# A change to a kernel

A Trainium2 kernel in raw Bass. Each change is traced through the code before it is run; then its result is given, and at the end why.

## The inputs

From the reference program:

~~~python
D_MODEL = 2048
BATCH = 1
SEQ = 512
DEPTH = 2
GRID_W = 64
HEAD_DIM = 128
A_HEADS = 8
A_KV_HEADS = 2
B_HEADS = 4
B_Q_LORA = 512
B_KV_LORA = 256
B_NOPE = 128
B_ROPE = 64
B_V = 128
C_HEADS = 4
WIN_ROWS = 8
WIN_COLS = 16
D_MIX = A_HEADS * HEAD_DIM + B_HEADS * B_V + C_HEADS * HEAD_DIM
Q_BLOCK = 128
ROPE_THETA = 10000.0
NORM_EPS = 1e-6
IN_SPLITS = (
    A_HEADS * HEAD_DIM,
    A_KV_HEADS * HEAD_DIM,
    A_KV_HEADS * HEAD_DIM,
    A_HEADS * HEAD_DIM,
    B_Q_LORA,
    B_KV_LORA,
    B_ROPE,
    B_HEADS * B_V,
    C_HEADS * HEAD_DIM,
    C_HEADS * HEAD_DIM,
    C_HEADS * HEAD_DIM,
    C_HEADS * HEAD_DIM,
)
D_IN = sum(IN_SPLITS)
D_MIX_2 = D_MODEL
EPS = 1e-6
SWA_HEAD_DIM = 64
SWA_HEADS = D_MIX_2 // 2 // SWA_HEAD_DIM
SWA_KV_HEADS = 4
SWA_GROUP = SWA_HEADS // SWA_KV_HEADS
SWA_WIDTH = SWA_HEADS * SWA_HEAD_DIM
SWA_KV_WIDTH = SWA_KV_HEADS * SWA_HEAD_DIM
WINDOW = 128
ROT_DIM = SWA_HEAD_DIM // 4
ROPE_THETA_2 = 500000.0
SG_GROUPS = 8
def setup_inputs(seed=0):
    out = dict(first_inputs(seed))
    for name, value in second_inputs(seed + 1).items():
        if name != "x":
            out[name + "_2"] = value
    return out
def setup_inputs(seed=0):
    import zlib
    import numpy as np
    out = dict(_drawn_inputs(seed))
    spreads = {}
    factors = {'b_mod_2': 4.894,
     'g_post_2': 4.7,
     'swa_sinks_2': 37.338,
     'sg_b_2': 4.845,
     'sg_ln_g_2': 8.0,
     'sg_ln_b_2': 47.18,
     'gla_b_gate_2': 6.691,
     'gla_norm_g_2': 5.774}
    for name, (base, spread) in spreads.items():
        noise = np.random.default_rng([zlib.crc32(name.encode()), seed]).standard_normal(out[name].shape)
        drawn = base * np.exp(spread * noise) if base else spread * noise
        out[name] = __import__('jax').numpy.asarray(drawn.astype(out[name].dtype))
    for name, factor in factors.items():
        out[name] = (out[name] * factor).astype(out[name].dtype)
    return out
~~~

## The kernel

This version passes the check below. Parts that the changes do not touch are left out, as marked.

~~~python
from contextlib import ExitStack
import numpy as np
import concourse.bass as bass
from concourse import mybir
F32 = mybir.dt.float32
F32R = mybir.dt.float32r
I32 = mybir.dt.int32
ALU = mybir.AluOpType
ACT = mybir.ActivationFunctionType
AX = mybir.AxisListType
P = 128
SEQ = 512
TT = SEQ // P
DM = 2048
KC = DM // P
PW = 512
ND = KC // 2
RS, RH = 2, 4
NOUT = DM // PW
NIN, NIN2 = 12, 11
NINS = NIN, NIN2
NP, NP2 = NIN + NOUT, NIN2 + NOUT
EPS = 1e-6
HD = 128
A_H, A_KV, B_H, C_H = 8, 2, 4, 4
B_Q, B_KV, B_NOPE, B_ROPE, B_V = 512, 256, 128, 64, 128
GRID_W = 64
DIN1 = 5952
# ... lines 29 to 35 stand in the diff
RPB_R, RPB_C = 15, 31
RPB_P = 2 * GRID_W - 1
GM = 14
MASKED = -1e30
S_H, S_KV, S_D, ROT = 16, 4, 64, 16
S_SC = S_D ** -0.5
SG_G, SG_C = 8, 64
G_H, G_DK, G_DV, G_RANK, CHUNK = 4, 64, 128, 16, 64
PAIRS = S_H // 2 * TT
LEVELS = 6
CUM, TAIL = LEVELS, LEVELS + 1
# ... lines 47 to 49 left out
    def __init__(self, sem, per, credit=0):
        self.sem, self.per, self.credit = sem, per, credit
        self.made = 0
    def at(self, blk, l, n):
        return l * self.per[blk] + (self.credit + n + (2 * self.per[0] if blk else 0))
    def next(self):
        self.made += 1
        return self.sem
    def now(self, blk, l):
        return self.at(blk, l, self.made)
def tables():
# ... lines 61 to 77 left out
    mask = np.where(near, 0.0, MASKED).astype(np.float32)
    return axial(HD), axial(B_ROPE), np.concatenate([mask, mask], 0)
def tables_2():
# ... lines 81 to 90 left out
    for n in range(LEVELS):
        half = CHUNK >> (n + 1)
# ... lines 93 to 101 left out
def build(nc, io, only_first=False):
    with ExitStack() as ctx:
# ... lines 104 to 120 left out
        late = sb("late", [P, 2 * KC * SEQ], at=ht_at)
        Y = sb("Y", [P, TT, DM])
# ... lines 123 to 139 left out
        ss = sb("ss", [P, 64])
# ... lines 141 to 162 left out
        PP, ZQ, ZT, ZK, ZV = 0, 4096, 8192, 10240, 12288
        def view(first, *shape, of=zone):
            size = int(np.prod(shape))
            names = "abcd"[:len(shape)]
            v = of[:, first:first + size]
            if len(shape) == 1:
                return v
            return v.rearrange(f"p ({' '.join(names)}) -> p {' '.join(names)}",
                               **{n: s for n, s in zip(names, shape)})
# ... lines 172 to 176 left out
        bank = [ctx.enter_context(nc.psum_tensor(f"bank{i}", [P, 512], F32)) for i in range(8)]
        LIN, JOB, OUTB, SCORE, TURN = bank[0:4], bank[0:2], bank[2:4], bank[4:6], bank[6:8]
        PAST = [bank[0:2], bank[6:8]]
        LEVEL = [bank[4:6], bank[0:2]]
        XP = bank[4:8]
        PAIR_SCORE, PAIR_TURN, PAIR_OUT, PAIR_JOB = [bank[2:4], bank[4:6]], bank[6], [bank[7], bank[1]], bank[0]
        MSUM = bank[7]
        rpb_dram = nc.dram_tensor("rpb_pad", (2 * C_H * RPB_R, RPB_P), F32, kind="Internal").ap()
# ... lines 185 to 188 left out
        def sem(name):
            return ctx.enter_context(nc.semaphore(name))
        def count(name, per1, per2=None, credit=0):
            return Count(sem(name), (per1, per1 if per2 is None else per2), credit)
# ... lines 193 to 221 left out
        prep = count("prep", 15, 18, credit=TT)
# ... lines 223 to 228 left out
        S_READY, SG_READY, LA_READY, QC_READY, Y_READY = 8, 9, 10, 11, 13
# ... lines 230 to 242 left out
        soft_act = count("soft_act", 0, 2)
        ajob_done = count("ajob_done", 0, 17)
        ajob_ev = count("ajob_ev", 0, 17, credit=2)
        ge_done = count("ge_done", 0, 2 + 2 * LEVELS)
        gt_done = count("gt_done", 0, 28)
# ... lines 248 to 257 stand in the diff
        mod_landed = [count(f"mod_landed{s}", 16 * NIN * KC // 2, 0) for s in range(2)]
        mod_used = count("mod_used", NIN * KC, 0, credit=2)
        mod_sum = count("mod_sum", NIN, 0, credit=1)
        mod_ev = count("mod_ev", NIN, 0, credit=1)
        mod_row = count("mod_row", 16 * NIN, 0, credit=1)
        dve_link = count("dve_link", DVE_LINKS1, DVE_LINKS2)
        aside = {}
        def apart(eng):
            if eng not in aside:
                aside[eng] = sem(f"aside{len(aside)}")
            eng.sem_inc(aside[eng], 1)
# ... lines 269 to 287 left out
        def tok(t):
            return slice(t * P, (t + 1) * P)
# ... lines 290 to 301 left out
        def turn_job(srcs, width, dst, scale=1.0):
            return ("turn", srcs, width, dst, scale)
        def mm_job(groups, n, dst, scale=1.0):
# ... lines 305 to 337 left out
        SINK = 2 * P
# ... lines 339 to 345 left out
        u_g, v_g = view(ZQ, TT, PW), view(ZQ + 2048, TT, PW)
# ... lines 347 to 349 left out
        qk_g, vv_g = view(ZV, TT, 2, G_H * G_DK), view(ZK, TT, G_H * G_DV)
        gate_w, gate_b, gla_g = view(PP + 3136, 256), view(PP + 3392, 256), view(PP + 3648, G_DV)
        gsum, gmasks = view(ZT, LEVELS + 2, P), view(ZT + 1024, LEVELS + 2, P)
        cgT = view(0, SEQ, of=late)
        lg, la = view(512, TT * 256, of=late), view(1536, TT, 256, of=late)
        soft = view(2560, TT * 256, of=late)
        eg = view(3584, 2, 2, 256, of=late)
        qke = late[:, 4608:6656].rearrange(
# ... lines 358 to 369 stand in the diff
                          (cgw_lo[:, k, :], act_hi[:, k, :]))], SEQ, cgT[0:G_RANK, :])
        JOBS_QC = [turn_job([qc_g[:, 2 * pr + i, tok(hp)] for i in range(2) for hp in range(2)], P,
                            qcT[:, 2 * pr:2 * pr + 2, :, :].rearrange("p t h n -> p (t h n)")) for pr in range(2)]
        @block.sync
        def _(sp):
            def double(blk, l, p, j, w, col, width=PW):
                sp.wait_ge(lo_done.sem, lo_done.at(blk, l, p * ND + j + 1 - RS))
                apart(sp)
                src = w[bass.ds(l, 1), 2 * j * P:(2 * j + 2) * P, bass.ds(col, width)]
                sp.dma_start(stage[:, j % RS, :, 0:width], src.rearrange("o (a p) n -> p (o a) n", p=P))\
# ... lines 380 to 383 left out
            def out_panel(blk, l, p, w, first=0, last=ND):
                for j in range(first, last):
                    double(blk, l, p, j, w, (p - NINS[blk]) * PW)
            def spread(dst, src, landed):
                sp.dma_start(dst, src.broadcast_to([P, src.shape[-1]])).then_inc(landed.sem, 16)
            sp.dma_start(rows[0:KC, :], io["c_2"].rearrange("o (k p) -> (o k) p", p=P)).then_inc(boot_dma, 16)
            for t in range(TT):
                sp.dma_start(Y[:, t, :], x_in[:, t, :]).then_inc(boot_x[t], 16)
            sp.wait_ge(boot_pe, 1)
            with sp.Fori(0, 2) as l:
# ... lines 394 to 415 left out
                for n, name in enumerate(("a_q_norm", "a_k_norm")):
                    src = io[name][bass.ds(l, 1), :]
                    sp.dma_start(view(PP + 2560 + n * HD, HD), src.broadcast_to([P, HD])).then_inc(a_in.sem, 16)
# ... lines 419 to 451 left out
            def rows_in(first, src):
                n = src.shape[-1] // P
                sp.dma_start(rows[first:first + n, :], src.rearrange("o (k p) -> (o k) p", p=P)).then_inc(small_in.sem, 16)
            with sp.Fori(0, 2) as l:
# ... lines 456 to 478 left out
                apart(sp)
# ... lines 480 to 485 left out
                with sp.Fori(8, 11) as p:
                    for j in range(ND):
                        double(1, l, p, j, io["w_in_2"], (p - 7) * PW + SU0)
                sp.wait_ge(prep.sem, prep.at(1, l, SG_READY + 1))
                apart(sp)
# ... lines 491 to 497 stand in the diff
                spread(view(ZK, DM), io["g_post_2"][one, :], gain_in)
                out_panel(1, l, NIN2, io["w_out_2"], LEAD)
                sp.wait_ge(x_saved.sem, x_saved.at(1, l, 16 * TT))
                apart(sp)
                sp.dma_start(xs, x_dram).then_inc(end_in.sem, 16)
                with sp.Fori(NIN2 + 1, NP2) as p:
                    out_panel(1, l, p, io["w_out_2"])
            sp.wait_ge(x_saved.sem, x_saved.at(1, 2, 16 * TT))
            apart(sp)
        @block.tensor
        def _(pe):
            def panel(blk, l, p, width=PW, src=None, n0=0, row=None):
                if src is not None:
                    for k in range(4):
                        turns(blk, l, n0, k, src)
                for j in range(ND):
                    pe.wait_ge(lo_done.sem, lo_done.at(blk, l, p * ND + j + 1))
                    for a in range(2):
                        k = 2 * j + a
                        hi_w, lo_w = whi[:, j % RH, a, 0:width], wlo[:, j % RH, a, 0:width]
                        if src is not None:
                            pe.wait_ge(xp_free.sem, xp_free.at(blk, l, n0 + k + 1))
                            if k + 4 < KC:
                                turns(blk, l, n0, k + 4, src)
                        for t in range(TT):
# ... lines 523 to 525 left out
                            hi_x, lo_x = act_hi[:, k, tok(t)], act_lo[:, k, tok(t)]
                            pe.matmul(out, hi_x, lo_w, start=(k == 0), stop=False)
                            pe.matmul(out, hi_x, hi_w, start=False, stop=False)
                            mm = pe.matmul(out, lo_x, hi_w, start=False, stop=(k == KC - 1))
                            if k == KC - 1:
                                mm.then_inc(lin_done.sem, 1)
                    if j < ND - 1:
                        mm.then_inc(w_used.sem, 1)
# ... lines 534 to 539 stand in the diff
                for t in range(TT):
                    tr = pe.transpose(XP[k % 4][:, tok(t)], src[:, t, tok(k)], ident[:, :])
                tr.then_inc(xp_done.sem, 1)
            def job(blk, l, n, jb):
                kind, parts, width, dst, scale = jb
                pe.wait_ge(job_ev.sem, job_ev.at(blk, l, n + 1 - 2))
                apart(pe)
                if kind == "turn":
                    for t, src in enumerate(parts):
                        mm = pe.transpose(JOB[n % 2][0:width, t * src.shape[0]:(t + 1) * src.shape[0]], src,
                                          ident[0:src.shape[0], 0:src.shape[0]])
                else:
                    for r, (lhs, rhs) in enumerate(parts):
                        mm = pe.matmul(JOB[n % 2][0:lhs.shape[-1], 0:width], lhs, rhs, start=(r == 0), stop=(r == len(parts) - 1))
                mm.then_inc(job_done.sem, 1)
            def score(blk, l, br, i):
# ... lines 556 to 558 left out
                for r, (lhs, rhs) in enumerate(parts):
                    mm = pe.matmul(SCORE[u % 2][:, 0:P * len(range(TT))], lhs, rhs, start=(r == 0),
                                   stop=(r == len(parts) - 1))
                mm.then_inc(score_done.sem, 1)
            def turn(blk, l, br, i):
# ... lines 564 to 566 left out
                for kt in range(len(range(TT))):
                    mm = pe.transpose(TURN[u % 2][:, tok(kt)], probs[:, u % 4, tok(kt)], ident[:, :])
                mm.then_inc(turn_done.sem, 1)
            def pv(blk, l, br, i):
# ... lines 571 to 574 left out
                for n, kt in enumerate(tiles):
                    mm = pe.matmul(OUTB[u % 2][:, 0:HD], probsT[:, u % 4, tok(n)], br["v"](i // 4, kt),
                                   start=(n == 0), stop=(n == len(tiles) - 1))
                mm.then_inc(pv_done.sem, 1)
# ... lines 579 to 680 left out
            def pair_turn(l, i):
# ... lines 682 to 684 left out
                for e in range(2):
                    for x in range(nk):
                        c = SINK - (nk - x) * P
                        mm = pe.transpose(PAIR_TURN[:, tok(e * nk + x)], probs_p[:, i % 3, e, c:c + P], ident[:, :])
                mm.then_inc(turn_done.sem, 1)
            def pair_pv(l, i):
# ... lines 691 to 693 left out
                for e, h in enumerate(pair_heads(i // 4)):
                    v = (S_KV + h // 4) * S_D
                    c = e * S_D
                    for x, kt in enumerate(ks):
                        mm = pe.matmul(PAIR_OUT[i % 2][:, c:c + S_D], probsT_p[:, i % 4, tok(e * len(ks) + x)], kv_s[:, kt, v:v + S_D],
                                       start=(x == 0), stop=(x == len(ks) - 1))
                mm.then_inc(pv_done.sem, 1)
            def swa(l):
                for n in range(J_KT, J_QT + 1):
                    pair_job(l, n)
                for i in range(PAIRS + 3):
                    if i % 4 == 0 and i < PAIRS:
                        hp = i // 4
# ... lines 707 to 716 left out
            def ajob(l, n, parts):
                pe.wait_ge(ajob_ev.sem, ajob_ev.at(1, l, n + 1 - 2))
                for lhs, rhs, c, w in parts:
                    mm = pe.matmul(OUTB[n % 2][:, c:c + w], lhs, rhs, start=True, stop=True)
                mm.then_inc(ajob_done.sem, 1)
            def decay_sums(l, n, level, pr):
                ajob(l, n, [(gsum[:, level, :], la[:, 2 * pr + i, :], i * 256, 256) for i in range(2)])
            def level_turns(l, g, level, t):
# ... lines 725 to 727 left out
                if level < LEVELS:
                    pe.wait_ge(ge_done.sem, ge_done.at(1, l, 2 + (s // (LEVELS + 1)) * LEVELS + level + 1))
                for w in range(2):
                    for hp in range(2):
                        src = qk_g[:, t, w, tok(hp)] if level == LEVELS else qke[:, s % 2, t % 2, w, tok(hp)]
                        mm = pe.transpose(TURN[g % 2][:, tok(2 * w + hp)], src, ident[:, :])
                mm.then_inc(gt_done.sem, 1)
            def level_scores(l, g):
# ... lines 736 to 738 left out
                if g >= 2:
                    pe.wait_ge(gm_done.sem, gm_done.at(1, l, g + 1 - 2))
                for hp in range(2):
                    for e in range(2):
                        half = slice(e * G_DK, (e + 1) * G_DK)
                        mm = pe.matmul(LEVEL[g % 2][e][:, tok(hp)], qkT[half, g % 2, 2 + hp, :], qkT[half, g % 2, hp, :],
                                       start=True, stop=True)
                mm.then_inc(gs_done.sem, 1)
            def gla(l):
# ... lines 748 to 752 left out
                for pr in range(2):
                    pe.wait_ge(job_ev.sem, job_ev.at(1, l, n + 1 + pr + 1 - 2))
                    for i in range(2):
                        mm = pe.matmul(JOB[(n + 1 + pr) % 2][:, i * 256:(i + 1) * 256], cgT[0:G_RANK, tok(2 * pr + i)],
                                       gate_w[0:G_RANK, :], start=True, stop=True)
                    mm.then_inc(job_done.sem, 1)
                pe.wait_ge(gla_in.sem, gla_in.at(1, l, 32))
                pe.wait_ge(prep.sem, prep.at(1, l, LA_READY + 1))
# ... lines 761 to 764 left out
                for pr in range(2):
                    pe.wait_ge(prep.sem, prep.at(1, l, QC_READY + pr + 1))
                    job(1, l, 20 + pr, JOBS_QC[pr])
                pe.wait_ge(ge_done.sem, ge_done.at(1, l, 2))
                for c in range(7):
                    t, half = c // 2, slice(c % 2 * CHUNK, (c % 2 + 1) * CHUNK)
                    pe.wait_ge(job_ev.sem, job_ev.at(1, l, 22 + c + 1 - 2))
                    apart(pe)
                    for hp in range(2):
                        for e in range(2):
                            h = 2 * hp + e
                            mm = pe.matmul(JOB[c % 2][e * G_DK:(e + 1) * G_DK, tok(hp)],
                                           kt_g[half, t, h * G_DK:(h + 1) * G_DK], vv_g[half, t, tok(h)],
                                           start=True, stop=True)
                    mm.then_inc(job_done.sem, 1)
                order = [(pr, level, i) for pr in range(2) for level in range(LEVELS + 1) for i in range(2)]
                decay_sums(l, 5, 0, 0)
                decay_sums(l, 6, 1, 0)
                for g in range(len(order) + 1):
                    if g < len(order):
                        pr, level, i = order[g]
                        level_turns(l, g, level, 2 * pr + i)
                        if i == 1:
                            k = pr * LEVELS + level + 2
                            if level < LEVELS and k < 2 * LEVELS:
# ... lines 790 to 811 stand in the diff
                job(1, l, 0, turn_job([rows[0:88, :]], P, None))
                pe.wait_ge(job_ev.sem, job_ev.at(1, l, 1))
                panel(1, l, 0, src=xs)
                apart(pe)
                with pe.Fori(1, 7) as p:
                    panel(1, l, p)
                banks_free(l, 7, 1)
                pe.wait_ge(prep.sem, prep.at(1, l, S_READY + 1))
                swa(l)
                apart(pe)
                with pe.Fori(7, 11) as p:
                    panel(1, l, p)
                banks_free(l, NIN2, 1)
                pe.wait_ge(gla_in.sem, gla_in.at(1, l, 32))
                pe.wait_ge(prep.sem, prep.at(1, l, SG_READY + 1))
                for n in range(2):
                    job(1, l, 11 + n, turn_job([sg_wt[:, 4 * n + i, :] for i in range(4)], P, None))
                for n in range(4):
                    pe.wait_ge(job_ev.sem, job_ev.at(1, l, max(13, 13 + n + 1 - 2)))
                    for i in range(2):
                        g = 2 * n + i
                        mm = pe.matmul(JOB[(13 + n) % 2][:, i * 256:(i + 1) * 256], sg_wT[:, g, :],
# ... lines 834 to 840 stand in the diff
                    panel(1, l, p)
        @block.scalar
        def _(act):
            def split_hi(blk, l, p, j, width=PW):
                act.wait_ge(w_landed[j % RS].sem, w_landed[j % RS].at(blk, l, 16 * (p * (ND // RS) + j // RS + 1)))
                used, n = ring_free(p, j)
                act.wait_ge(used.sem, used.at(blk, l, n))
                act.activation(whi[:, j % RH, :, 0:width], stage[:, j % RS, :, 0:width], ACT.Copy)\
                   .then_inc(hi_done.sem, 1)
            def panel(blk, l, p, take, width=PW, after=True, next_width=PW, between=None, turned=None, row=None):
                if turned:
                    for k in range(2 * LEAD):
                        turned(k)
# ... lines 854 to 867 left out
            def take_copy(dst, width=PW, blk=0):
                def go(l, p):
                    for t in (0, 2):
                        act.wait_ge(lin_done.sem, lin_done.at(blk, l, p * TT + t + 1))
                        act.activation(dst(t, p), LIN[t][:, 0:width], ACT.Copy).then_inc(lin_free[t].sem, 1)
# ... lines 873 to 890 left out
            def mod_row_out(l, p):
                act.wait_ge(mod_sum.sem, mod_sum.at(0, l, p + 1))
                act.wait_ge(mod_row.sem, mod_row.at(0, l, 16 * p))
                act.activation(mrow[:, :], MSUM[0:1, :], ACT.Copy).then_inc(mod_ev.sem, 1)
# ... lines 895 to 898 left out
            def square_sums(blk, l):
                for t in range(TT):
                    act.wait_ge(prep.sem, prep.at(blk, l, t + 1 - TT))
                    if blk == 0:
                        act.wait_ge(boot_x[t], 16)
                    act.dma_start(x_dram[:, t, :], Y[:, t, :]).then_inc(x_saved.sem, 16)
                    act.activation(xs[:, t, :], Y[:, t, :], ACT.Square, accum_out=ss[:, t:t + 1])\
                       .then_inc(sq_done.sem, 1)
            def turned_hi(blk, l, n0, scale):
                def go(k):
                    act.wait_ge(xp_done.sem, xp_done.at(blk, l, n0 + k + 1))
                    s = scale if isinstance(scale, float) else scale[:, k:k + 1]
                    act.activation(act_hi[:, k, :], XP[k % 4][:, :], ACT.Copy, scale=s).then_inc(xp_hi.sem, 1)
                return go
# ... lines 913 to 944 left out
            def pair_exp(l, i):
                w = P * len(keys_of(i % 4))
                act.wait_ge(turn_done.sem, turn_done.at(1, l, i + 1 - 3))
                for e in range(2):
                    act.wait_ge(max_done.sem, max_done.at(1, l, 2 * i + e + 1))
                    ins = act.activation(probs_p[:, i % 3, e, SINK - w:SINK + 1], PAIR_SCORE[i % 2][e][:, SINK - w:SINK + 1],
# ... lines 951 to 964 left out
            def out_panel(blk, l, p, after, turned=None, row=None):
                panel(blk, l, p, None, after=after, turned=turned, row=row)
                for t in range(TT):
                    act.wait_ge(sq_done.sem, sq_done.at(blk, l, TT + (p - NINS[blk]) * TT + t - 1))
                    act.wait_ge(lin_done.sem, lin_done.at(blk, l, p * TT + t + 1))
                    act.activation((mprod, junk)[t % 2][:, :], LIN[t][:, :], ACT.Square,
                                   accum_out=ss[:, bass.ds(TT + t * NOUT + p - NINS[blk], 1)]).then_inc(sq_done.sem, 1)
# ... lines 972 to 1011 left out
            def gelu_between(l):
                def go(j):
# ... lines 1014 to 1020 left out
                    if j % 2 == 0:
                        act.activation(gelu_tmp, x.rearrange("p t n -> p (t n)"), ACT.Square).then_inc(gelu_act.sem, 1)
# ... lines 1023 to 1025 left out
            def take_decays(l, n, dst):
                act.wait_ge(ajob_done.sem, ajob_done.at(1, l, n + 1))
                act.activation(dst, OUTB[n % 2][:, 0:512], ACT.Exp).then_inc(ajob_ev.sem, 1)
            def gla(l):
# ... lines 1030 to 1033 left out
                for n in range(4):
                    if n >= 2:
                        act.wait_ge(prep.sem, prep.at(1, l, QC_READY + n + 1 - 2))
                    take_decays(l, n, eg[:, n % 2, :, :].rearrange("p t n -> p (t n)"))
                act.wait_ge(ajob_done.sem, ajob_done.at(1, l, 5))
                act.activation(decay[:, :, :].rearrange("p h c -> p (h c)"), OUTB[0][:, 0:16], ACT.Exp).then_inc(ajob_ev.sem, 1)
# ... lines 1040 to 1044 left out
                for g in range(4 * (LEVELS + 1)):
# ... lines 1046 to 1050 left out
                    pr, level, i = g // (2 * LEVELS + 2), g // 2 % (LEVELS + 1), g % 2
# ... lines 1052 to 1054 left out
            with act.Fori(0, 2) as l:
# ... lines 1056 to 1058 left out
                act.wait_ge(prep.sem, prep.at(1, l, XS_READY + 1))
                panel(1, l, 0, take_queries(0), turned=turned_mod(l))
                panel(1, l, 1, take_queries(1), between=sines(l))
                panel(1, l, 2, take_copy(lambda t, p: kv_s[:, t, :], blk=1))
                with act.Fori(3, 7) as p:
# ... lines 1064 to 1066 left out
                with act.Fori(7, 9) as p:
                    panel(1, l, p, take_copy(lambda t, p: zone[:, bass.ds(ZQ + (p - 7) * 2048 + t * PW, PW)], blk=1))
                panel(1, l, 9, take_copy(lambda t, p: view(ZV, TT, PW)[:, t, :], blk=1), between=gelu_between(l))
                def cg_high(j):
                    if j == 3:
                        act.wait_ge(cg_in.sem, cg_in.at(1, l, 16))
# ... lines 1073 to 1079 stand in the diff
            for t in range(TT):
                act.wait_ge(prep.sem, prep.at(1, 2, t + 1 - TT))
                act.dma_start(x_dram[:, t, :], Y[:, t, :]).then_inc(x_saved.sem, 16)
        @block.vector
        def _(dve):
# ... lines 1085 to 1091 left out
            def mod_pair(l, q, i):
                for k in (2 * i, 2 * i + 1):
# ... lines 1094 to 1100 left out
                    else:
                        dve.wait_ge(mod_used.sem, mod_used.at(0, l, m))
                        apart(dve)
                        dve.scalar_tensor_tensor(out=macc[:, :], in0=wmod[:, k % 2, :], scalar=csil[:, k:k + 1],
                                                 in1=macc[:, :], op0=ALU.mult, op1=ALU.add).then_inc(mod_used.sem, 1)
# ... lines 1106 to 1125 left out
            def take_copy(dst, width=PW, blk=0):
                def go(l, p):
                    for t in (1, 3):
                        dve.wait_ge(lin_done.sem, lin_done.at(blk, l, p * TT + t + 1))
                        dve.tensor_copy(dst(t, p), LIN[t][:, 0:width]).then_inc(lin_free[t].sem, 1)
# ... lines 1131 to 1187 left out
            def take_job(blk, l, n, jb):
                kind, parts, width, dst, scale = jb
# ... lines 1190 to 1232 left out
            def out_panel(blk, l, p, after, between=None, turned=None, mod=None):
                panel(blk, l, p, None, after=after, between=between, turned=turned, mod=mod)
                for t in range(TT):
                    dve.wait_ge(sq_done.sem, sq_done.at(blk, l, TT + (p - NINS[blk]) * TT + t + 1))
                    dve.tensor_tensor(Y[:, t, bass.ds((p - NINS[blk]) * PW, PW)], LIN[t][:, :],
                                      zone[:, bass.ds(ZT + (p - NINS[blk]) * PW, PW)], ALU.mult).then_inc(lin_free[t].sem, 1)
# ... lines 1239 to 1253 left out
            def over(ap, n):
                return ap.unsqueeze(1).broadcast_to([P, n, ap.shape[-1]])
# ... lines 1256 to 1549 left out
            def spatial(l):
# ... lines 1551 to 1556 left out
                for n in range(4):
                    dve.wait_ge(job_done.sem, job_done.at(1, l, 13 + n + 1))
                    for i in range(2):
                        g = 2 * n + i
                        tmp = view(PP + (n % 2) * PW + i * 256, TT, SG_C)
                        src = JOB[(13 + n) % 2][:, i * 256:(i + 1) * 256].rearrange("p (t c) -> p t c", t=TT)
                        ins = dve.scalar_tensor_tensor(out=tmp, in0=src, scalar=bias_c[:, g:g + 1],
                                                       in1=u_g[:, :, g * SG_C:(g + 1) * SG_C], op0=ALU.add, op1=ALU.mult)
                        if i == 1:
                            ins.then_inc(job_ev.sem, 1)
                        else:
                            ins.then_inc(dve_link.next(), 1)
# ... lines 1569 to 1574 left out
            def gla(l):
                dve.wait_ge(job_done.sem, job_done.at(1, l, 18))
                dve.tensor_copy(cgT[0:G_RANK, :], JOB[1][0:G_RANK, :]).then_inc(job_ev.sem, 1)
                for pr in range(2):
                    dve.wait_ge(job_done.sem, job_done.at(1, l, 18 + pr + 1))
                    dve.tensor_tensor(lg[:, pr * 512:(pr + 1) * 512].rearrange("p (t n) -> p t n", t=2),
                                      JOB[pr % 2][:, :].rearrange("p (t n) -> p t n", t=2),
                                      over(gate_b, 2), ALU.add).then_inc(job_ev.sem, 1)
# ... lines 1583 to 1585 left out
                dve.tensor_scalar(qk_g[:, :, 0, :], qk_g[:, :, 0, :], G_DK ** -0.5, None, ALU.mult).then_inc(dve_link.next(), 1)
                dve.wait_ge(soft_act.sem, soft_act.at(1, l, 2))
                dve.scalar_tensor_tensor(out=la.rearrange("p t n -> p (t n)"), in0=lg, scalar=0.0, in1=soft,
                                         op0=ALU.min, op1=ALU.subtract).then_inc(prep.sem, 1)
                dve.wait_ge(dve_link.sem, dve_link.now(1, l))
                for n in range(2):
                    dve.wait_ge(ajob_ev.sem, ajob_ev.at(1, l, n + 1))
                    dve.tensor_tensor(qc_g[:, 2 * n:2 * n + 2, :], qk_g[:, 2 * n:2 * n + 2, 0, :], eg[:, n % 2, :, :],
                                      ALU.mult).then_inc(prep.sem, 1)
                for n in range(2):
                    dve.wait_ge(ajob_ev.sem, ajob_ev.at(1, l, 2 + n + 1))
# ... lines 1597 to 1600 left out
                dve.wait_ge(ajob_ev.sem, ajob_ev.at(1, l, 5))
                dve.memset(state[:, 0, :, :], 0.0).then_inc(dve_link.next(), 1)
                for c in range(7):
# ... lines 1604 to 1610 left out
                    for hp in range(2):
                        ins = dve.scalar_tensor_tensor(out=state[:, c + 1, hp, :], in0=state[:, c, hp, :],
                                                       scalar=decay[:, hp, c:c + 1], in1=JOB[c % 2][:, tok(hp)],
                                                       op0=ALU.mult, op1=ALU.add)
                        if hp == 0:
                            ins.then_inc(dve_link.next(), 1)
                        else:
                            ins.then_inc(job_ev.sem, 1)
                def decayed(k):
                    pr, level = k // LEVELS, k % LEVELS
                    s = pr * (LEVELS + 1) + level
                    dve.wait_ge(ajob_ev.sem, ajob_ev.at(1, l, 5 + k + 1))
                    if s >= 2:
                        dve.wait_ge(gt_done.sem, gt_done.at(1, l, 2 * (s - 1)))
                    for i in range(2):
                        ins = dve.tensor_tensor(qke[:, s % 2, i, :, :], qk_g[:, 2 * pr + i, :, :],
                                                over(eg[:, k % 2, i, :], 2), ALU.mult)
                        if i == 0:
                            ins.then_inc(dve_link.next(), 1)
                        else:
                            ins.then_inc(ge_done.sem, 1)
                decayed(0)
                for g in range(4 * (LEVELS + 1)):
                    pr, level, i = g // (2 * LEVELS + 2), g // 2 % (LEVELS + 1), g % 2
                    t = 2 * pr + i
# ... lines 1636 to 1648 stand in the diff
                            ins.then_inc(gm_done.sem, 1)
# ... lines 1650 to 1674 stand in the diff
                                                   op0=ALU.mult, op1=ALU.mult)
                    if n < TT * G_H - 1:
                        ins.then_inc(dve_link.next(), 1)
                    else:
                        ins.then_inc(prep.sem, 1)
            with dve.Fori(0, 2) as l:
# ... lines 1681 to 1684 left out
                dve.tensor_tensor(cols[:, 32:48], cols[:, 32:48], cols[:, 64:80], ALU.add).then_inc(dve_link.next(), 1)
                dve.tensor_tensor(cols[:, 16:32], cols[:, 16:32], cols[:, 48:64], ALU.add).then_inc(dve_link.next(), 1)
                dve.tensor_scalar(bias_c[:, :], cols[:, 80:88], 0.5, None, ALU.mult).then_inc(dve_link.next(), 1)
                dve.wait_ge(dve_link.sem, dve_link.now(1, l))
                dve.scalar_tensor_tensor(out=cols[:, 0:16], in0=cols[:, 32:48], scalar=1.0, in1=cols[:, 0:16],
                                         op0=ALU.add, op1=ALU.mult).then_inc(dve_link.next(), 1)
# ... lines 1691 to 1704 left out
                with dve.Fori(7, 9) as p:
                    panel(1, l, p, take_copy(lambda t, p: zone[:, bass.ds(ZQ + (p - 7) * 2048 + t * PW, PW)], blk=1))
                panel(1, l, 9, take_copy(lambda t, p: view(ZV, TT, PW)[:, t, :], blk=1), between=gelu_between(l))
                panel(1, l, 10, take_copy(lambda t, p: vv_g[:, t, :], blk=1), between=norm_between(l))
                for t in range(TT):
                    dve.wait_ge(lin_free[t].sem, lin_free[t].at(1, l, NIN2))
                dve.wait_ge(gla_in.sem, gla_in.at(1, l, 32))
# ... lines 1712 to 1717 stand in the diff
                        dve.tensor_tensor(g, g, view(ZV, DM), ALU.add).then_inc(dve_link.next(), 1)
                        dve.wait_ge(dve_link.sem, dve_link.now(1, l))
                        dve.tensor_tensor(g, g, view(ZK, DM), ALU.mult).then_inc(dve_link.next(), 1)
                        dve.wait_ge(dve_link.sem, dve_link.now(1, l))
                out_panel(1, l, NIN2, True, gains, turned=turned_lo(1, l, KC, 0.5))
                with dve.Fori(NIN2 + 1, NP2 - 1) as p:
                    out_panel(1, l, p, True)
                out_panel(1, l, NP2 - 1, False)
                residual(1, l)
                assert dve_link.made == DVE_LINKS2, dve_link.made
        @block.gpsimd
        def _(pool):
# ... lines 1730 to 1738 left out
            def mod_loads(l, p):
                for k in range(KC):
                    pool.wait_ge(mod_used.sem, mod_used.at(0, l, p * KC + k + 1 - 2))
                    apart(pool)
                    src = io["w_mod_2"][bass.ds(l, 1), k * P:(k + 1) * P, bass.ds(p * PW, PW)]
                    pool.dma_start(wmod[:, k % 2, :], src.rearrange("o p n -> (o p) n"))\
                        .then_inc(mod_landed[k % 2].sem, 16)
            def bias_tiles(l):
                for h in range(C_H):
                    for rr in range(2):
                        src = bass.AP(tensor=rpb_dram.tensor,
                                      offset=((l * C_H + h) * RPB_R + 1 - rr) * RPB_P + GRID_W - 1,
                                      ap=[[RPB_P, GM], [-1, GRID_W], [1, GRID_W]])
                        pool.dma_start(g_dram[l, rr * GRID_W:(rr + 1) * GRID_W, h].rearrange("c m k -> m c k"), src)\
                            .then_inc(g_built.sem, 16)
            for l in range(2):
                if l == 0:
                    pool.wait_ge(boot_rpb, 16)
                    pool.dma_start(rpb_dram, rpb_pad[0:2 * C_H * RPB_R, :]).then_inc(boot_rpb, 16)
                    pool.wait_ge(boot_rpb, 32)
# ... lines 1759 to 1775 stand in the diff
          "gla_norm_g_2"]
def kernel(**inputs):
    import concourse.bacc as bacc
    from concourse.bass_utils import run_bass_kernel_spmd
    nc = bacc.Bacc("TRN2", target_bir_lowering=False, num_devices=1)
# ... lines 1781 to 1785 left out
    io = {name: nc.dram_tensor(f"in_{name}", a.shape, mybir.dt.from_np(a.dtype), kind="ExternalInput").ap()
          for name, a in arrays.items()}
    io["out"] = nc.dram_tensor("out_0", (1, SEQ, DM), F32, kind="ExternalOutput").ap()
# ... lines 1789 to 1791 left out
~~~

## The check

Each version is built for the chip and then run in the instruction-level simulator with its race detector on. The run must end, and the outputs must be finite and agree with the reference within bounds. A version can fail by a data race, a semaphore race, a deadlock, NaN or inf, wrong values, a read of memory that it has not written, or a refusal by the build. The simulator fills memory that was never written with NaN and refuses most reads of bytes that still belong to an earlier tile. The race detector takes semaphore waits and drains, with what follows from them, as order. Queue order serves between TensorE's matmuls and transposes, except in the row-tile case below; on another engine it does not order a compute instruction's write after an earlier compute instruction's read, whatever the distance. It also counts as data races, when nothing orders them, two engines on one PSUM bank and 32-partition quadrant, reads included; two matmuls from different row tiles of one tiling mode into one bank and quadrant; and two Pool instructions in which different Q7 cores both read or both write the same 16 partitions, the cores being counted from each operand's start partition. A wait on an engine's compute instruction covers its earlier compute instructions. Most reads of SBUF or PSUM bytes last written under another tensor's name are refused, padding included.

## Change 1, to the kernel above

~~~diff
--- before.py
+++ after.py
@@ -29,7 +29,7 @@
 A_Q0, B_CQ0, B_CKV0, B_G0, C_Q0 = 0, 2560, 3072, 3392, 3904
 B_CKV_W = B_KV + B_ROPE
 LEAD = 2
-DVE_LINKS1, DVE_LINKS2 = 236, 302
+DVE_LINKS1, DVE_LINKS2 = 236, 294
 SC_A, SC_B, SC_C = HD ** -0.5, (B_NOPE + B_ROPE) ** -0.5, HD ** -0.5
 Y_B, Y_C = 1024, 1536
 UNITS = 64
@@ -248,10 +248,9 @@
         gte_done = count("gte_done", 0, 28)
         gs_done = count("gs_done", 0, 28)
         gm_done = count("gm_done", 0, 28)
-        ga_done = count("ga_done", 0, 24)
         go_done = count("go_done", 0, TT)
-        go_free = count("go_free", 0, TT)
-        go_copied = count("go_copied", 0, TT)
+        go_free = count("go_free", 0, 2 * TT)
+        go_sq = count("go_sq", 0, TT)
         end_in = count("end_in", 16, 16)
         gain_in = count("gain_in", 16, 16 * 3)
         x_saved = count("x_saved", 16 * TT)
@@ -358,12 +357,11 @@
             "p (r t w n) -> p r t w n", r=2, t=2, w=2)
         qkT = view(6656, 2, 4, P, of=late)
         sacc = view(7680, TT, 2, 2 * P, of=late)
-        stmp = view(9728, 2, 2, 2 * P, of=late)
         kt_g, qc_g = view(10752, TT, 256, of=late), view(11776, TT, 256, of=late)
         qcT = view(12800, TT, 2, P, of=late)
         state = view(13824, 8, 2, P, of=late)
         og = view(ZQ, TT, G_H, G_DV)
-        osq = view(ZQ + 2048, G_H, G_DV)
+        osq = view(ZQ + 2048, TT, G_H, G_DV)
         turn_tmp = view(ZT, 2, SEQ)
         JOB_CG = mm_job([(w, x) for k in range(KC) for w, x in
                          ((cgw_hi[:, k, :], act_lo[:, k, :]), (cgw_hi[:, k, :], act_hi[:, k, :]),
@@ -491,7 +489,7 @@
                 sp.dma_start(gsum, io["gla_sums"]).then_inc(gla_in.sem, 16)
                 sp.dma_start(gmasks, io["gla_masks"]).then_inc(gla_in.sem, 16)
                 out_panel(1, l, NIN2, io["w_out_2"], 0, LEAD)
-                sp.wait_ge(prep.sem, prep.at(1, l, Y_READY + 1))
+                sp.wait_ge(go_done.sem, go_done.at(1, l, TT))
                 apart(sp)
                 spread(view(ZT, DM), mod_dram[one, 2 * DM:3 * DM], gain_in)
                 spread(view(ZV, DM), io["b_mod_2"][one, 2 * DM:3 * DM], gain_in)
@@ -534,6 +532,8 @@
                     if j == 0 and row is not None:
                         mod_row_sum(l, row)
             def turns(blk, l, n0, k, src):
+                if src is Y and blk == 1 and k == Y_C // P:
+                    pe.wait_ge(prep.sem, prep.at(1, l, Y_READY + 1))
                 if src is xs and k % (KC // 2) == 0:
                     pe.wait_ge(prep.sem, prep.at(blk, l, XS_READY + (2 * k // KC + 1) * TT))
                 pe.wait_ge(xp_free.sem, xp_free.at(blk, l, n0 + k + 1 - 4))
@@ -790,22 +790,21 @@
                                 decay_sums(l, 5 + k, k % LEVELS, k // LEVELS)
                     if g >= 1:
                         level_scores(l, g - 1)
-                pe.wait_ge(ga_done.sem, ga_done.at(1, l, 24))
+                pe.wait_ge(gm_done.sem, gm_done.at(1, l, 28))
                 pe.wait_ge(job_ev.sem, job_ev.at(1, l, 29))
+                pe.wait_ge(ajob_ev.sem, ajob_ev.at(1, l, 17))
                 for t in range(TT):
-                    if t >= 2:
-                        pe.wait_ge(go_free.sem, go_free.at(1, l, t + 1 - 2))
                     apart(pe)
                     for h in range(G_H):
                         hp, e = h // 2, h % 2
+                        pe.matmul(bank[2 * t + e][:, tok(hp)], sacc[:, t, e, tok(hp)], vv_g[:, t, tok(h)], start=True, stop=False)
                         for half in range(2):
                             c = 2 * t + half
-                            pe.matmul(PAST[t % 2][e][half * CHUNK:(half + 1) * CHUNK, tok(hp)],
-                                      qcT[e * G_DK:(e + 1) * G_DK, t, hp, half * CHUNK:(half + 1) * CHUNK],
-                                      state[e * G_DK:(e + 1) * G_DK, c, hp, :], start=True, stop=True)
-                        mm = pe.matmul(OUTB[t % 2][:, tok(h)], sacc[:, t, e, tok(hp)], vv_g[:, t, tok(h)],
-                                       start=True, stop=True)
+                            mm = pe.matmul(bank[2 * t + e][half * CHUNK:(half + 1) * CHUNK, tok(hp)],
+                                           qcT[e * G_DK:(e + 1) * G_DK, t, hp, half * CHUNK:(half + 1) * CHUNK],
+                                           state[e * G_DK:(e + 1) * G_DK, c, hp, :], start=False, stop=True)
                     mm.then_inc(go_done.sem, 1)
+                pe.wait_ge(go_free.sem, go_free.at(1, l, 2 * TT))
             with pe.Fori(0, 2) as l:
                 pe.wait_ge(small_in.sem, small_in.at(1, l, 96))
                 pe.wait_ge(lin_free[0].sem, lin_free[0].at(1, l, 0))
@@ -834,7 +833,6 @@
                                        v_g[:, :, g * SG_C:(g + 1) * SG_C], start=True, stop=True)
                     mm.then_inc(job_done.sem, 1)
                 gla(l)
-                pe.wait_ge(prep.sem, prep.at(1, l, Y_READY + 1))
                 panel(1, l, NIN2, src=Y, n0=KC)
                 apart(pe)
                 with pe.Fori(NIN2 + 1, NP2) as p:
@@ -1073,7 +1071,19 @@
                         act.activation(cgw_hi[:, :, :], cgw[:, :, :], ACT.Copy).then_inc(cg_hi.sem, 1)
                 panel(1, l, 10, take_copy(lambda t, p: vv_g[:, t, :], blk=1), between=cg_high)
                 gla(l)
-                out_panel(1, l, NIN2, True, turned=turned_hi(1, l, KC, 0.5))
+                for t in range(TT):
+                    act.wait_ge(go_done.sem, go_done.at(1, l, t + 1))
+                    for e in range(2):
+                        act.activation(og[:, t, :, :].rearrange("p (h e) v -> p e h v", e=2)[:, e, :, :],
+                                       bank[2 * t + e][:, 0:256].rearrange("p (h v) -> p h v", h=2), ACT.Copy)                           .then_inc(go_free.sem, 1)
+                high = turned_hi(1, l, KC, 0.5)
+                def high_then_squares(k):
+                    high(k)
+                    if k == 2 * LEAD - 1:
+                        for t in range(TT):
+                            act.wait_ge(go_free.sem, go_free.at(1, l, 2 * t + 2))
+                            act.activation(osq[:, t, :, :], og[:, t, :, :], ACT.Square).then_inc(go_sq.sem, 1)
+                out_panel(1, l, NIN2, True, turned=high_then_squares)
                 with act.Fori(NIN2 + 1, NP2 - 1) as p:
                     out_panel(1, l, p, True)
                 out_panel(1, l, NP2 - 1, False)
@@ -1636,13 +1646,18 @@
                     if i == 0 and level < LEVELS and pr * LEVELS + level + 1 < 2 * LEVELS:
                         decayed(pr * LEVELS + level + 1)
                     dve.wait_ge(gs_done.sem, gs_done.at(1, l, g + 1))
-                    if level >= 1 and not (pr == 0 and level == 1):
-                        dve.wait_ge(ga_done.sem, ga_done.at(1, l, pr * 12 + (level - 1) * 2 + i + 1 - 2))
+                    if level >= 1:
+                        dve.wait_ge(gm_done.sem, gm_done.at(1, l, g + 1 - 2))
                     for e in range(2):
-                        dst = sacc[:, t, e, :] if level == 0 else stmp[:, g % 2, e, :]
-                        ins = dve.tensor_tensor(dst.rearrange("p (h n) -> p h n", h=2),
-                                                LEVEL[g % 2][e][:, 0:256].rearrange("p (h n) -> p h n", h=2),
-                                                over(gmasks[:, level, :], 2), ALU.mult)
+                        dst = sacc[:, t, e, :].rearrange("p (h n) -> p h n", h=2)
+                        s = LEVEL[g % 2][e][:, 0:256].rearrange("p (h n) -> p h n", h=2)
+                        mask = over(gmasks[:, level, :], 2)
+                        if level == 0:
+                            ins = dve.tensor_tensor(dst, s, mask, ALU.mult)
+                        else:
+                            if e == 0:
+                                apart(dve)
+                            ins = dve.copy_predicated(dst, mask.bitcast(I32), s)
                         if e == 0:
                             ins.then_inc(dve_link.next(), 1)
                         else:
@@ -1650,25 +1665,13 @@
                 for t in range(TT):
                     y = Y[:, t, Y_C:DM].rearrange("p (h v) -> p h v", h=G_H)
                     dve.tensor_tensor(y, y, over(gla_g, G_H), ALU.mult).then_inc(dve_link.next(), 1)
+            def gla_roots(l):
                 for t in range(TT):
-                    dve.wait_ge(go_done.sem, go_done.at(1, l, t + 1))
-                    dve.tensor_copy(og[:, t, :, :], OUTB[t % 2][:, :].rearrange("p (h v) -> p h v", h=G_H))\
-                       .then_inc(go_copied.sem, 1)
-                    dve.wait_ge(go_copied.sem, go_copied.at(1, l, t + 1))
-                    for e in range(2):
-                        half = og[:, t, :, :].rearrange("p (h e) v -> p h e v", e=2)[:, :, e, :]
-                        ins = dve.tensor_tensor(half, half, PAST[t % 2][e][:, 0:256].rearrange("p (h v) -> p h v", h=2), ALU.add)
-                        if e == 0:
-                            ins.then_inc(dve_link.next(), 1)
-                        else:
-                            ins.then_inc(go_free.sem, 1)
-                    dve.wait_ge(go_free.sem, go_free.at(1, l, t + 1))
-                    dve.wait_ge(dve_link.sem, dve_link.now(1, l))
-                    dve.tensor_tensor(osq, og[:, t, :, :], og[:, t, :, :], ALU.mult).then_inc(dve_link.next(), 1)
-                    dve.wait_ge(dve_link.sem, dve_link.now(1, l))
-                    dve.tensor_reduce(ss[:, t * G_H:(t + 1) * G_H], osq, AX.X, ALU.add).then_inc(dve_link.next(), 1)
+                    dve.wait_ge(go_sq.sem, go_sq.at(1, l, t + 1))
+                    dve.tensor_reduce(ss[:, t * G_H:(t + 1) * G_H], osq[:, t, :, :], AX.X, ALU.add).then_inc(dve_link.next(), 1)
                 rsqrt(1, l, TT * G_H, G_DV)
-                for n in range(TT * G_H):
+            def gla_gated(l, ts):
+                for n in range(ts[0] * G_H, (ts[-1] + 1) * G_H):
                     t, h = n // G_H, n % G_H
                     y = Y[:, t, Y_C + h * G_DV:Y_C + (h + 1) * G_DV]
                     ins = dve.scalar_tensor_tensor(out=y, in0=og[:, t, h, :], scalar=rs[:, n:n + 1], in1=y,
@@ -1712,6 +1715,10 @@
                 spatial(l)
                 gla(l)
                 def gains(j):
+                    if j == 2:
+                        gla_roots(l)
+                    elif j in (3, 4):
+                        gla_gated(l, (2 * j - 6, 2 * j - 5))
                     if j == ND - 1:
                         g = view(ZT, DM)
                         dve.wait_ge(gain_in.sem, gain_in.at(1, l, 48))
@@ -1759,17 +1766,6 @@
                 bias_tiles(l)
                 with pool.Fori(0, NIN) as p:
                     mod_loads(l, p)
-            with pool.Fori(0, 2) as l:
-                for g in range(4 * (LEVELS + 1)):
-                    pr, level, i = g // (2 * LEVELS + 2), g // 2 % (LEVELS + 1), g % 2
-                    if level == 0:
-                        continue
-                    n = pr * 12 + (level - 1) * 2 + i
-                    pool.wait_ge(gm_done.sem, gm_done.at(1, l, g + 1))
-                    if n >= 2:
-                        pool.wait_ge(ga_done.sem, ga_done.at(1, l, n - 1))
-                    acc = sacc[:, 2 * pr + i, :, :]
-                    pool.tensor_tensor(acc, acc, stmp[:, g % 2, :, :], ALU.add).then_inc(ga_done.sem, 1)
 INPUTS = ["x", "norm_pre", "norm_post", "w_in", "a_q_norm", "a_k_norm", "b_q_norm", "b_kv_norm", "b_w_uq", "b_w_ukv",
           "c_rpb", "w_out", "c_2", "positions_2", "w_mod_2", "b_mod_2", "g_pre_2", "g_post_2", "w_in_2", "w_out_2",
           "swa_sinks_2", "sg_w_2", "sg_b_2", "sg_ln_g_2", "sg_ln_b_2", "gla_w_gate_up_2", "gla_b_gate_2",
~~~

### Trace

**Step 1. Inventory.**
- `DVE_LINKS2` goes from 302 to 294.
- `ga_done` and `go_copied` go. `go_free` is `2 * TT` per layer, and `go_sq` is new at `TT`.
- `stmp` goes. `osq` grows to 2048 elements at `ZQ + 2048`.
- SP loads ZT, ZV and ZK after `go_done` TT instead of `Y_READY + 1`.
- `turns` on PE waits for `Y_READY + 1` only at k = 12. The wait before panel `NIN2` is removed.
- GLA outputs accumulate in `bank[2 * t + e]`, banks 0..7. New PE waits: `gm_done` 28, `ajob_ev` 17, `go_free` 8.
- ACT copies the banks to `og`, then writes squares to `osq` after `high(3)`.
- DVE masks with `copy_predicated` into `sacc`.
- `gla_roots` and `gla_gated` move into `gains` at j = 2, 3, 4.
- The Pool adder loop goes.

**Step 2. Link count.** Removed per t: the e = 0 add, the square and the reduce, 12 in all. `gla_roots` adds 4 reduces. The gated loop still gives 15 links and one `prep`. 302 - 12 + 4 = 294, so the assert holds.

**Step 3. Are `sacc` updates ordered?** At g = 2 (pr 0, level 1, i 0), `gm_done.at(1, l, 1)` covers g = 0, which wrote `sacc[:, 0]`. At g = 16 the wait is 15, covering g = 14. At g = 27 it is 26, covering g = 25. The e = 0 write precedes the e = 1 increment on one engine and is covered. Level 0 initialises all 256 columns. The Pool waits leave together with their increments. `copy_predicated` has one PSUM input, an SBUF mask and an SBUF output, all from partition 0. The Trainium skill's limit of one PSUM tensor input per VectorE instruction is kept. The old sum needed disjoint 0/1 masks; their construction is left out, but a selection gives that sum if they are disjoint.

**Step 4. Accumulation flags.** For t = 0, h = 0: bank 0, columns 0..127, K = 128, `start=True`. Then two K = 64 matmuls at rows 0..63 go to output partitions 0..63 and 64..127, `start=False`. h = 2 uses bank 0, columns 128..255, and its start clears only bits, after the h = 0 group has ended. h = 1 uses rows 64..127 and bank 1. Each bank therefore sees one K = 64 row tile, so the two 64-row tiles never meet in a bank. The 128-row matmul is of another tiling mode.

**Step 5. Are all eight banks free?** Banks 0 and 1: `job_ev` 29 and `gm_done` 28. Banks 2 and 3: `ajob_ev` 17, and the ajobs are 5 + 12 = 17. Banks 4 and 5: `gm_done`. Banks 6 and 7: the last masked score depends on the last evacuated turn through `gs_done`. After the outputs PE waits `go_free` 8, which is 4 t × 2 e, before XP or LIN is reused. That closes.

**Step 6. Early turns of Y.** For k = 0..11 the columns are 0..1535. Their DVE writers precede gm 28 and any ACT writers precede `go_free`. k = 12 begins at column 1536 and has the `Y_READY` wait. The early turns are ordered.

**Step 7. New location of `og` and `osq`.** `og` is zone 4096..6143 and `osq` is 6144..8191, ending exactly at ZT. The earlier `u_g` and `v_g` readers are covered by gm 28 and PE order. DVE waits for `go_sq`, which also covers the ACT copies to `og`.

**Step 8. Gain loads.** ZT held `gmasks`, ZK `vv_g`, ZV `qk_g`. After `go_done` 4, PE has read all of `vv_g`, and gm 28 came before. No later DVE line shown reads them before `gain_in`. These three loads close.

**Step 9. What else did the removed SP wait protect?** Later SP runs `sp.dma_start(xs, x_dram)`. Where is `xs`? Its line is left out, so sizes must serve. In KiB: Y 32, late 64, zone to ZV + 2048 = 14336 floats 56, `stage` 8, `whi` and `wlo` 32. That is 192 of about 208 usable in the Trainium skill's SBUF page. A separate 32 KiB `xs` does not fit. `late` is 16384 floats, exactly `act_hi` plus `act_lo`, and is live in these panels. Y is live too, and `stage` is too small. So `xs` must lie in zone. The gains occupy 8192..14335 then, which leaves 0..8191. That contains both `og` and `osq`.

**Step 10. Order of this DMA against the moved DVE reads.** Before it, SP waits in `double` for j = 7: `lo_done.at(blk, l, p * ND + j + 1 - RS)` = p·8 + 6, the split of j = 5. The `x_saved` wait concerns DMAs issued at the layer's start. `apart(sp)` only increments.

DVE reads `og` in `gains(3)` (t 0, 1) and `gains(4)` (t 2, 3). When is split 5 made? The DVE panel loop is left out, but SP feeds `out_panel(..., 0, LEAD)` ahead and ACT starts with `turned` for `range(2 * LEAD)`. Both point to a lead of two; if DVE's loop makes its splits two ahead of its index, split 5 falls in iteration 3 and `gains(4)` follows it. Nothing SP waits for would then cover the gated reads of iteration 4, and perhaps not those of iteration 3. Formerly `Y_READY + 1` covered them all.

A DMA overwriting `og` while DVE reads it would then be unordered: a write after read between engines with no semaphore. Late gated reads could also take x instead of `og`.

**Step 11. Deadlock at k = 12?** PE calls `turns(12)` at k = 8, j = 4, and needs `Y_READY` from `gains(4)`. If DVE's loop ran two pairs ahead of its index too, it would handle turned k = 12 in iteration 4. If that came before `between(4)`, a cycle would follow; if after, none. The order is in omitted lines, so this stays open.

**Step 12. `ss` and `rs`.** Reduces write `ss[:, 0:16]` at j = 2. ACT's `accum_out` into column 4 and above waits for `lin_done`, which follows the PE wait for `Y_READY`. That is ordered. The body of `rsqrt` is left out.

**Step 13. Weighing.** The strongest finding is the `xs` reload, which likely lost its ordering after the reads of `og`. It rests on the inferred place of `xs` and the inferred lead. The cycle at k = 12 is the second possibility. PSUM, flags and counts look sound. The forecast is a data race between the SP DMA into `xs` and the DVE gated reads.

Verdict before the run: it fails with a data race (chance of passing: 27 in 100).

### Result

The version passed the check. It also gave the right result on a Trainium2 chip.

## Why change 1 passed

A near version deadlocked:

~~~text
DeadlockException: Deadlock detected!
simulate(): machine quiescent with 5 timeline(s) still parked — deadlock:
  Core 0: SP waits for DVE, DVE waits for ACT, ACT waits for SP.
  The program has branches, so an instruction said to be still to come may never run.
  Core 0: SP is stuck at I-1446 (EventSemaphore, just before kernel.py:386): prep (Sem135) is 47 and must be >= 48. DVE I-16272 (TensorScalarPtr, kernel.py:1180) adds 1 on each pass of its loop, and DVE is stuck in that loop at I-18324; 17 more instructions would add to it.
[cut]
~~~

From that version to this one:

~~~diff
--- before.py
+++ after.py
@@ -490,5 +490,5 @@
                 sp.dma_start(gmasks, io["gla_masks"]).then_inc(gla_in.sem, 16)
                 out_panel(1, l, NIN2, io["w_out_2"], 0, LEAD)
-                sp.wait_ge(prep.sem, prep.at(1, l, Y_READY + 1))
+                sp.wait_ge(go_done.sem, go_done.at(1, l, TT))
                 apart(sp)
                 spread(view(ZT, DM), mod_dram[one, 2 * DM:3 * DM], gain_in)
~~~

The easiest place to break is SP's load of the gains. The change moves the increment that `Y_READY + 1` needs out of `gla(l)` into `gains(4)`, inside DVE's panel `NIN2`. Before the gain loads SP sends only pairs 0 and 1 (`LEAD = 2`) of that panel.

The near version kept `prep.at(1, l, Y_READY + 1)` there. For layer 0 that is 4 + 30 + 14 = 48, the message's number, and `prep` stands at 47. The message gives the cycle: SP waits for DVE, DVE for ACT, ACT for SP. Likely ACT lacks the next weight pair and DVE lacks ACT's split; the message does not name those two waits.

`sp.wait_ge(go_done.sem, go_done.at(1, l, TT))` breaks the cycle, since PE makes those increments before its panel `NIN2`. It is also late enough. PE waited for `gm_done` 28, so DVE is done with `gmasks` and `qk_g`. The fourth `go_done` follows the last read of `vv_g`. The loads at ZT, ZK and ZV miss `og` and `osq`, which fill 4096 to 8191.

The deciding rule comes from the code: a wait must not need an increment that lies behind its own engine's later work. The message confirms it.

The trace in hindsight. Steps 9 and 10 together led to the wrong forecast. "So `xs` must lie in zone" came from a space sum over inferred sizes, the zone's being a lower bound from its views, and "Both point to a lead of two" was taken as DVE's order of splits. The two together made the forecast of a race. The recount 7 + 1 - 2 = 6 is right, but it orders nothing against `gains(4)` until the place of `xs` and DVE's order are known. The race detector reported none in this version, so the claimed pair does not stand; which assumption failed is not settled.

Step 8 tested the new SP wait only for overwriting. It never asked why the wait moved. `LEAD`, the wait in `double`, and `elif j in (3, 4)` would have shown that the old wait starves the panel.

Step 11's second fault, a cycle at k = 12, is not in the passing version: the run ended. Steps 2 to 8 hold on a recount.

To carry over. When an increment moves into a pipelined loop, check each engine that waits for it: if that engine also feeds the loop, count whether enough was fed before the wait. Do not turn an inferred buffer address into a race.
